# A change to a kernel

A Trainium2 kernel in Tile for eight cores. Each change is traced through the code before it is run; then its result is given, and at the end why.

## The inputs

From the reference program:

~~~python
D_MODEL = 1024
BATCH = 1
SEQ = 512
DEPTH = 1
HEAD_DIM = 64
D_MIX = D_MODEL
SWA_WIDTH = D_MIX // 2
MOBA_WIDTH = D_MIX - SWA_WIDTH
SWA_Q_HEADS = SWA_WIDTH // HEAD_DIM
SWA_KV_HEADS = 2
SWA_KV_WIDTH = SWA_KV_HEADS * HEAD_DIM
MOBA_HEADS = MOBA_WIDTH // HEAD_DIM
N_HEADS_TOTAL = SWA_Q_HEADS + MOBA_HEADS
WINDOW = 128
SWA_BLOCK = 128
MOBA_BLOCK = 256
MOBA_TOPK = 3
MOBA_QCHUNK = 32
NUM_BUCKETS = 32
MAX_DISTANCE = 1024
PLE_DIM = 256
RMS_EPS = 1e-6
IN_SPLITS = (SWA_WIDTH, SWA_KV_WIDTH, SWA_KV_WIDTH, SWA_WIDTH,
             MOBA_WIDTH, MOBA_WIDTH, MOBA_WIDTH, MOBA_WIDTH)
IN_COLS = sum(IN_SPLITS)
kernel_name = "hybrid_swa_sink_moba_t5bias_ple"
_drawn_inputs = setup_float32
def setup_float32(seed: int = 0) -> dict:
    key = jax.random.key(0)
    ks = jax.random.split(key, 12)
    f32 = jnp.float32
    return {
        "x": jax.random.normal(ks[0], (BATCH, SEQ, D_MODEL), f32),
        "p": jax.random.normal(ks[1], (DEPTH, BATCH, SEQ, PLE_DIM), f32),
        "norm_in": 1.0 + 0.02 * jax.random.normal(ks[2], (DEPTH, D_MODEL), f32),
        "w_in": jax.random.normal(ks[3], (DEPTH, D_MODEL, IN_COLS), f32) * D_MODEL ** -0.5,
        "sinks": 0.5 * jax.random.normal(ks[4], (DEPTH, SWA_Q_HEADS), f32),
        "rel_bias": 0.5 * jax.random.normal(ks[5], (NUM_BUCKETS, N_HEADS_TOTAL), f32),
        "w_out": jax.random.normal(ks[6], (DEPTH, D_MIX, D_MODEL), f32) * D_MIX ** -0.5,
        "ple_norm": 1.0 + 0.02 * jax.random.normal(ks[7], (DEPTH, D_MODEL), f32),
        "w_ple_gate": jax.random.normal(ks[8], (DEPTH, D_MODEL, D_MODEL), f32) * D_MODEL ** -0.5,
        "w_ple_proj": jax.random.normal(ks[9], (DEPTH, PLE_DIM, D_MODEL), f32) * (0.5 * PLE_DIM ** -0.5),
        "final_norm": 1.0 + 0.02 * jax.random.normal(ks[10], (D_MODEL,), f32),
    }
def setup_float32(seed=0):
    import zlib
    import numpy as np
    out = dict(_drawn_inputs(seed))
    spreads = {}
    factors = {'norm_in': 8.0,
     'sinks': 54.619,
     'ple_norm': 64.0,
     'final_norm': 8.539,
     'p': 7.411,
     'w_ple_gate': 8.0,
     'w_ple_proj': 7.444}
    for name, (base, spread) in spreads.items():
        noise = np.random.default_rng([zlib.crc32(name.encode()), seed]).standard_normal(out[name].shape)
        drawn = base * np.exp(spread * noise) if base else spread * noise
        out[name] = __import__('jax').numpy.asarray(drawn.astype(out[name].dtype))
    for name, factor in factors.items():
        out[name] = (out[name] * factor).astype(out[name].dtype)
    return out
def setup_inputs():
    return {k: jnp.asarray(v).astype(jnp.bfloat16) for k, v in setup_float32(0).items()}
~~~

## The kernel

This version passes the check below.

~~~python
import math
from contextlib import ExitStack
import numpy as np
import ml_dtypes
import concourse.bass as bass
import concourse.tile as tile
from concourse import mybir
from concourse.kernels.custom_comms.operand import get_peer_info
from concourse.libnrt import PhysicalAddress, logical_to_physical_core_id
F32 = mybir.dt.float32
BF = mybir.dt.bfloat16
F16 = mybir.dt.float16
F32R = mybir.dt.float32r
ALU = mybir.AluOpType
ACTF = mybir.ActivationFunctionType
AX = mybir.AxisListType
GROUPS = [list(range(8))]
NEG = -1.0e30
EPS = 1e-6
MS = 1.0 / 64.0
def input_shard_spec():
    return {}
def _bucket(d):
    n = max(int(d), 0)
    if n < 16:
        return n
    v = np.float32(np.log(np.float32(n) / np.float32(16))) / np.float32(math.log(1024 / 16)) * np.float32(16)
    return min(16 + int(v), 31)
def _onehots():
    oh = np.zeros((33, 1024), np.float32)
    for y in range(640):
        d = 511 - y
        if d >= 0:
            oh[_bucket(d), y] = 1.0
        else:
            oh[32, y] = NEG
    for y in range(384):
        d = 255 - y
        if 0 <= d < 128:
            oh[_bucket(d), 640 + y] = 1.0
        else:
            oh[32, 640 + y] = NEG
    return oh.astype(ml_dtypes.bfloat16)
def _consts():
    c = np.zeros((128, 256), np.float32)
    c[:, 0:128] = np.eye(128)
    c[:, 128:256] = np.eye(128)[::-1]
    return c.astype(ml_dtypes.bfloat16)
def kernel(tc, ins, outs):
    nc = tc.nc
    x = ins["x"][0]
    p = ins["p"][0][0]
    w_in = ins["w_in"][0]
    w_out = ins["w_out"][0]
    w_gate = ins["w_ple_gate"][0]
    w_proj = ins["w_ple_proj"][0]
    out = outs[0][0]
    oh_d = nc.inline_tensor(_onehots(), "bias_onehot")
    cst_d = nc.inline_tensor(_consts(), "const_mats")
    rv_d = nc.dram_tensor("rv_scratch", [1024], BF)
    engs = {mybir.EngineType.PE, mybir.EngineType.Activation, mybir.EngineType.DVE,
            mybir.EngineType.Pool, mybir.EngineType.SP}
    with (
        tc.sbuf_pool(name="sb", bufs=1) as sb,
        tc.sbuf_pool(name="att", bufs=2) as att,
        tc.psum_pool(name="ps", bufs=1) as ps,
        tc.manual_schedule(engines=engs),
        ExitStack() as stack,
    ):
        def bank(i, shape, dt, name):
            return ps.tile(shape, dt, name=name, tag="b%d" % i)
        def warm(b_, n_, w=512):
            w_ = bank(b_, [128, 512], F32, "wrm")
            for _ in range(n_):
                nc.tensor.matmul(w_[:, 0:w], zt[:, 0:128], zt[:, 0:w], start=True, stop=True)
        def hold(dma, after):
            tc.add_manual_dep(dma.ins, after.ins.name, mybir.DependencyInfo(mybir.DependencyClass.Sync, mybir.DependencyReason.DATA), reason="keep the DMA engines free for the exchange")
        tab = sb.tile([33, 16], BF, name="tab")
        nc.vector.memset(tab[:], 1.0)
        zt = sb.tile([128, 512], BF, name="zt")
        nc.vector.memset(zt[:], 0.0)
        tl = sb.tile([128, 1], F32, name="tl")
        nc.scalar.activation(tl[:], zt[:, 0:1], ACTF.Exp)
        nc.scalar.dma_start(out=tab[0:32, :], in_=ins["rel_bias"][:, :])
        oh = sb.tile([33, 1024], BF, name="oh")
        nc.scalar.dma_start(out=oh[:], in_=oh_d[:, :])
        gg = sb.tile([16, 128], BF, name="gg")
        nc.gpsimd.dma_start(out=gg[0:8, :], in_=ins["norm_in"][0].rearrange("(k p) -> k p", p=128))
        nc.gpsimd.dma_start(out=gg[8:16, :], in_=ins["ple_norm"][0].rearrange("(k p) -> k p", p=128))
        cst = sb.tile([128, 256], BF, name="cst")
        xs = sb.tile([128, 4, 1024], BF, name="xs")
        for t in range(4):
            nc.sync.dma_start(out=xs[:, t, :], in_=x[t * 128:(t + 1) * 128, :])
            if t == 0:
                nc.sync.dma_start(out=cst[:], in_=cst_d[:, :])
        pid = nc.sync.partition_id()
        warm(7, 6)
        ident = cst[:, 0:128]
        anti = cst[:, 128:256]
        pidg = nc.gpsimd.partition_id()
        tc2 = sb.tile([33, 2], BF, name="tc2")
        nc.gpsimd.tensor_copy(out=tc2[:].rearrange("p (s o) -> p s o", o=1),
                              in_=tab[:].rearrange("p (s h) -> p s h", s=2)[:, :, bass.ds(pidg, 1)])
        id32 = sb.tile([128, 128], F32, name="id32")
        nc.gpsimd.tensor_copy(out=id32[:], in_=ident)
        id16 = sb.tile([128, 128], F16, name="id16")
        nc.gpsimd.tensor_copy(out=id16[:], in_=ident)
        mhalf = sb.tile([128, 4], F32, name="mhalf")
        nc.gpsimd.memset(mhalf[:], -0.5)
        sel = sb.tile([4, 4, 128], F32R, name="sel")
        nc.gpsimd.tensor_copy(out=sel[:], in_=ident[0:4, 0:4].unsqueeze(2).broadcast_to([4, 4, 128]))
        idm = sb.tile([32, 32], BF, name="idm")
        nc.gpsimd.tensor_scalar(out=idm[:], in0=cst[0:32, 0:32], scalar1=MS, scalar2=None, op0=ALU.mult)
        sink = sb.tile([128, 8], BF, name="sink")
        nc.gpsimd.dma_start(out=sink[:], in_=ins["sinks"][0:1, :].broadcast_to([128, 8]))
        mA = [sb.tile([128, 8, 32], F16, name="mA%d" % c) for c in range(2)]
        ev = [sb.tile([128, 2, 1024], BF, name="ev%d" % c) for c in range(2)]
        cc = stack.enter_context(tc.collective(replica_groups=GROUPS, shared_outs=[t[:] for t in mA + ev], sems=7))
        W = sb.tile([128, 8, 8, 64], BF, name="W")
        SEG = [(0, 1), (1280, 1), (512, 4), (1792, 1), (768, 1), (2816, 1), (640, 4), (2304, 1)]
        def load_w(s):
            o, dv = SEG[s]
            h = pid if dv == 1 else pid // 4
            nc.sync.dma_start(
                out=W[:, :, s, :],
                in_=w_in[:, o:o + 512 // dv].rearrange("(k p) c -> p k c", p=128)[:, :, bass.ds(h * 64, 64)],
            )
        TB = sb.tile([128, 512], BF, name="TB")
        TS = sb.tile([128, 256], BF, name="TS")
        BB = sb.tile([128, 512], BF, name="BB")
        BS = sb.tile([128, 256], BF, name="BS")
        za = [sb.tile([128, 257], F32, name="za%d" % i) for i in range(2)]
        nsk = sb.tile([128, 1], F32, name="nsk")
        rvc = sb.tile([128, 8], F32, name="rvc")
        rv = sb.tile([8, 128], BF, name="rv")
        wo = sb.tile([128, 8, 1024], BF, name="wo")
        wg = sb.tile([128, 8, 1024], BF, name="wg")
        wp = sb.tile([128, 2, 1024], BF, name="wp")
        xm = sb.tile([32, 2, 1024], BF, name="xm")
        pm = sb.tile([32, 2, 256], BF, name="pm")
        fn = sb.tile([128, 256], BF, name="fn")
        xg = sb.tile([128, 8, 512], F16, name="xg")
        ss = sb.tile([128, 5], F32, name="ss")
        sqj = sb.tile([128, 1024], BF, name="sqj")
        sqj2 = sb.tile([128, 1024], BF, name="sqj2")
        rm = sb.tile([128, 4], F32, name="rm")
        r1 = sb.tile([128, 4], F32, name="r1")
        rh = sb.tile([128, 4], F32, name="rh")
        rT = sb.tile([4, 128], F32R, name="rT")
        rbc = sb.tile([128, 512], F32, name="rbc")
        gf = sb.tile([128, 16], F32, name="gf")
        xt = [bank(k, [128, 2, 512], BF, "xt%d" % k) for k in range(4)]
        def xpose(t, ks=range(8)):
            for k in ks:
                nc.tensor.transpose(xt[k // 2][:, k % 2, t * 128:(t + 1) * 128], xs[:, t, k * 128:(k + 1) * 128], ident)
        def sq_act(t, c0, c1, o):
            nc.scalar.activation(sqj[:, c0:c1], xs[:, t, c0:c1], ACTF.Square, accum_out=ss[:, o:o + 1])
        def sq_dve(t, c0, c1, o):
            nc.vector.scalar_tensor_tensor(
                out=sqj2[:, c0:c1], in0=xs[:, t, c0:c1], scalar=1.0, in1=xs[:, t, c0:c1],
                op0=ALU.mult, op1=ALU.mult, accum_out=ss[:, o:o + 1])
        xpose(0)
        sq_act(0, 0, 1024, 0)
        sq_dve(1, 0, 1024, 1)
        xpose(1)
        rvp = bank(6, [128, 8], F32, "rvp")
        for j in range(8):
            h = 1 if j < 5 else 0
            nc.tensor.matmul(rvp[:, j:j + 1], oh[:, j * 128:(j + 1) * 128], tc2[:, h:h + 1], start=(j == 0), stop=True, skip_group_check=True)
        gps = bank(4, [128, 16], BF, "gps")
        nc.tensor.transpose(gps[:], gg[:], ident[0:16, 0:16])
        nc.vector.tensor_copy(out=rvc[:], in_=rvp[:])
        nc.vector.tensor_copy(out=gf[:], in_=gps[:])
        xpose(2, range(0, 5))
        rvt = bank(5, [8, 128], F32, "rvt")
        nc.tensor.transpose(rvt[:], rvc[:], id32[:])
        nc.vector.tensor_copy(out=rv[:], in_=rvt[:])
        xpose(2, range(5, 8))
        sq_act(2, 0, 1024, 2)
        xpose(3)
        sq_dve(3, 0, 512, 3)
        sq_act(3, 512, 1024, 4)
        warm(7, 3)
        KO = [0, 2, 1, 3, 4, 6, 5, 7]
        for n_, k in enumerate(KO):
            src = xt[k // 2][:, k % 2, :]
            if k in (0, 1, 6):
                nc.scalar.activation(xg[:, k, :], src, ACTF.Copy, scale=gf[:, k:k + 1])
            else:
                nc.vector.tensor_scalar(out=xg[:, k, :], in0=src, scalar1=gf[:, k:k + 1], scalar2=None, op0=ALU.mult)
            if n_ == 1:
                nc.vector.tensor_tensor(out=ss[:, 3:4], in0=ss[:, 3:4], in1=ss[:, 4:5], op=ALU.add)
                nc.vector.tensor_scalar(out=rm[:], in0=ss[:, 0:4], scalar1=1.0 / 1024, scalar2=EPS, op0=ALU.mult, op1=ALU.add)
                nc.gpsimd.tensor_tensor(out=r1[:], in0=rm[:], in1=mhalf[:], op=ALU.pow)
                nc.gpsimd.tensor_scalar(out=nsk[:], in0=sink[:, bass.ds(pidg, 1)], scalar1=-1.0, scalar2=None, op0=ALU.mult)
                for i in range(2):
                    nc.gpsimd.tensor_copy(out=za[i][:, 256:257], in_=nsk[:])
        for s in range(5):
            load_w(s)
        nc.sync.dma_start(out=rv_d[:].rearrange("(a b) -> a b", a=8), in_=rv[:])
        for s in range(5, 6):
            load_w(s)
        rva = rv_d[:]
        nc.sync.dma_start(out=TB[:], in_=bass.AP(rva.tensor, 0, [[1, 128], [1, 512]]))
        nc.sync.dma_start(out=TS[:], in_=bass.AP(rva.tensor, 640, [[1, 128], [1, 256]]))
        for s in range(6, 8):
            load_w(s)
        big = []
        for k in range(0, 8, 2):
            for h in range(2):
                big.append(nc.sync.dma_start(
                    out=wo[h * 64:(h + 1) * 64, k:k + 2],
                    in_=w_out[h * 512 + k * 64:h * 512 + (k + 2) * 64, :].rearrange("(s p) n -> p s n", p=64),
                ))
        for k in range(8):
            big.append(nc.sync.dma_start(out=wg[:, k, :], in_=w_gate[k * 128:(k + 1) * 128, :]))
        for k in range(2):
            big.append(nc.sync.dma_start(out=wp[:, k, :], in_=w_proj[k * 128:(k + 1) * 128, :]))
        for n in range(4, len(big)):
            hold(big[n], big[n - 4])
        qT = sb.tile([128, 512], F16, name="qT")
        kT = sb.tile([128, 512], F16, name="kT")
        qps = bank(4, [128, 512], F32, "qps")
        kps = [bank(5, [128, 256], F32, "kps0"), bank(7, [128, 256], F32, "kps1")]
        for k in KO:
            nc.tensor.matmul(qps[:], W[:, k, 0:2, :].rearrange("p a b -> p (a b)"), xg[:, k, :], start=(k == KO[0]), stop=(k == KO[-1]))
            if k == KO[-2]:
                rtp = bank(6, [4, 128], F32, "rtp")
                nc.tensor.transpose(rtp[:], r1[:], id32[:])
        nc.vector.tensor_copy(out=rT[:], in_=rtp[:])
        rbp = bank(0, [128, 512], F32, "rbp")
        for c in range(2):
            for k in KO:
                nc.tensor.matmul(kps[c][:], W[:, k, 2:4, :].rearrange("p a b -> p (a b)"), xg[:, k, c * 256:(c + 1) * 256], start=(k == KO[0]), stop=(k == KO[-1]))
                if c == 0 and k == KO[3]:
                    for t in range(4):
                        nc.tensor.matmul(rbp[:, t * 128:(t + 1) * 128], sel[:, t, :], rT[:], start=True, stop=True)
                if c == 1 and k == KO[3]:
                    bsp = bank(6, [128, 256], F32, "bsp")
                    nc.tensor.matmul(bsp[:], anti, TS[:], start=True, stop=True)
                    bbp = bank(1, [128, 512], F32, "bbp")
                    nc.tensor.matmul(bbp[:], anti, TB[:], start=True, stop=True)
        nc.scalar.copy(rbc[:], rbp[:])
        nc.scalar.activation(BS[:], bsp[:], ACTF.Copy, scale=-1.0)
        nc.scalar.activation(BB[:], bbp[:], ACTF.Copy, scale=-1.0)
        nc.vector.tensor_scalar(out=rh[:], in0=r1[:], scalar1=0.5 * MS, scalar2=None, op0=ALU.mult)
        f1 = sb.tile([128, 32], F32, name="f1")
        fold = sb.tile([128, 4, 32], F32, name="fold")
        nc.vector.tensor_reduce(f1[:], ident.rearrange("p (b m) -> p m b", m=32), axis=AX.X, op=ALU.add)
        nc.gpsimd.dma_start(out=xm[:], in_=x.rearrange("(c n) f -> n c f", c=2)[bass.ds(pidg * 32, 32)])
        nc.gpsimd.dma_start(out=pm[:], in_=p.rearrange("(c n) f -> n c f", c=2)[bass.ds(pidg * 32, 32)])
        for q in range(4):
            nc.gpsimd.dma_start(
                out=fn[q * 32:(q + 1) * 32, :],
                in_=ins["final_norm"][q * 256:(q + 1) * 256].unsqueeze(0).broadcast_to([32, 256]),
            )
        nc.gpsimd.tensor_copy(out=fold[:], in_=f1[:].unsqueeze(1).broadcast_to([128, 4, 32]))
        def evac_q(c):
            cs = slice(c * 256, (c + 1) * 256)
            nc.vector.scalar_tensor_tensor(out=qT[:, cs], in0=qps[:, cs], scalar=-0.125, in1=rbc[:, cs], op0=ALU.mult, op1=ALU.mult)
        def evac_k(c):
            cs = slice(c * 256, (c + 1) * 256)
            nc.vector.tensor_tensor(out=kT[:, cs], in0=kps[c][:], in1=rbc[:, cs], op=ALU.mult)
        v = sb.tile([128, 4, 128], F16, name="v")
        g = sb.tile([128, 4, 128], F32, name="g")
        th = sb.tile([128, 4, 128], F32, name="th")
        sg = sb.tile([128, 4, 128], F32, name="sg")
        vgp = {}
        def proj(c, s, tl_=(0, 1)):
            if 0 in tl_:
                vgp[c, s] = bank(s // 2 - 2, [128, 2, 128], F32, "vg%d%d" % (c, s))
            for t in tl_:
                for k in range(8):
                    nc.tensor.matmul(
                        vgp[c, s][:, t, :], xg[:, k, (2 * c + t) * 128:(2 * c + t + 1) * 128],
                        W[:, k, s:s + 2, :].rearrange("p a b -> p (a b)"),
                        start=(k == 0 and t == 0), stop=(k == 7), skip_group_check=True,
                    )
        def half(c):
            return slice(2 * c, 2 * c + 2)
        def v_evac(c):
            nc.vector.tensor_tensor(out=v[:, half(c)], in0=vgp[c, 6][:], in1=rh[:, half(c)].unsqueeze(2).broadcast_to([128, 2, 128]), op=ALU.mult)
        def g_evac(c):
            nc.vector.tensor_tensor(out=g[:, half(c)], in0=vgp[c, 4][:], in1=r1[:, half(c)].unsqueeze(2).broadcast_to([128, 2, 128]), op=ALU.mult)
        def g_tanh(c):
            nc.scalar.activation(th[:, half(c)], g[:, half(c)], ACTF.Tanh, scale=0.5)
        def g_silu(c):
            nc.vector.scalar_tensor_tensor(out=sg[:, half(c)], in0=th[:, half(c)], scalar=1.0, in1=g[:, half(c)], op0=ALU.add, op1=ALU.mult)
        mixT = [sb.tile([128, 256], F16, name="mixT%d" % c) for c in range(2)]
        st = {}
        def lo_(i):
            return 0 if i else 128
        def scores(i):
            n = 128 * (i + 1)
            lo = lo_(i)
            Sa = bank(2 + 2 * (i % 2), [128, 256], F32, "Sa%d" % i)
            Sb = bank(3 + 2 * (i % 2), [128, 512], F32, "Sb%d" % i)
            nc.tensor.matmul(Sa[:, lo:256], qT[0:64, i * 128:(i + 1) * 128], kT[0:64, 128 * (i - 1) + lo:128 * (i + 1)], start=True, stop=True)
            nc.tensor.matmul(Sb[:, 0:n], qT[64:128, i * 128:(i + 1) * 128], kT[64:128, 0:n], start=True, stop=True)
            st[i] = dict(Sa=Sa, Sb=Sb)
            st[i]["nm"] = att.tile([128, 2], F32, name="nm")
            st[i]["sums"] = att.tile([128, 2], F32, name="sums")
        def max_a(i):
            lo = lo_(i)
            nc.vector.tensor_tensor_reduce(out=za[i % 2][:, lo:256], in0=st[i]["Sa"][:, lo:256], in1=BS[:, lo:256],
                                           scale=1.0, scalar=nsk[:], op0=ALU.add, op1=ALU.min, accum_out=st[i]["nm"][:, 0:1])
        def max_b(i):
            n = 128 * (i + 1)
            st[i]["zb"] = att.tile([128, 512], F32, name="zb")
            nc.vector.tensor_tensor_reduce(out=st[i]["zb"][:, 0:n], in0=st[i]["Sb"][:, 0:n], in1=BB[:, 512 - n:512],
                                           scale=1.0, scalar=3.0e38, op0=ALU.add, op1=ALU.min, accum_out=st[i]["nm"][:, 1:2])
        def exp_a(i):
            d, lo = st[i], lo_(i)
            d["Pa"] = att.tile([128, 257], F16, name="Pa")
            nc.scalar.activation(d["Pa"][:, lo:257], za[i % 2][:, lo:257], ACTF.Exp, bias=d["nm"][:, 0:1], scale=-1.0, accum_out=d["sums"][:, 0:1])
        def exp_b(i):
            d, n = st[i], 128 * (i + 1)
            d["Pb"] = att.tile([128, 512], F16, name="Pb")
            nc.scalar.activation(d["Pb"][:, 0:n], d["zb"][:, 0:n], ACTF.Exp, bias=d["nm"][:, 1:2], scale=-1.0, accum_out=d["sums"][:, 1:2])
        def ptrans(i):
            d = st[i]
            j0 = 0 if i else 1
            PT = bank(6 + i % 2, [128, 6, 128], F16, "PT%d" % i)
            d["PT"] = PT
            if i == 3:
                d["PT2"] = bank(0, [128, 3, 128], F16, "PTx")
            for j in range(j0, 2):
                nc.tensor.transpose(PT[:, j, :], d["Pa"][:, j * 128:(j + 1) * 128], id16[:])
            for j in range(i + 1):
                o = d["PT2"][:, j - 1, :] if i == 3 and j > 0 else PT[:, 2 + j, :]
                nc.tensor.transpose(o, d["Pb"][:, j * 128:(j + 1) * 128], id16[:])
        def pt_copy(i, act=False):
            d = st[i]
            j0, PT = (0 if i else 1), d["PT"]
            d["PTs"] = att.tile([128, 6, 128], F16, name="PTs")
            if i == 3:
                nc.scalar.copy(d["PTs"][:, 0:3, :], PT[:, 0:3, :])
                nc.vector.tensor_copy(out=d["PTs"][:, 3:6, :], in_=d["PT2"][:])
            elif act:
                nc.scalar.copy(d["PTs"][:, j0:3 + i, :], PT[:, j0:3 + i, :])
            else:
                nc.vector.tensor_copy(out=d["PTs"][:, j0:3 + i, :], in_=PT[:, j0:3 + i, :])
        def recip(i):
            d = st[i]
            d["rs"] = att.tile([128, 2], F32, name="rs")
            nc.vector.reciprocal(out=d["rs"][:], in_=d["sums"][:])
        def scale_gate(i):
            c = i // 2
            if i % 2 == 0:
                st["sgr", c] = att.tile([128, 4, 64], F32, name="sgr")
            h = 2 * (i % 2)
            nc.gpsimd.tensor_tensor(
                out=st["sgr", c][:, h:h + 2, :], in0=sg[:, i, :].rearrange("p (s d) -> p s d", s=2),
                in1=st[i]["rs"][:].unsqueeze(2).broadcast_to([128, 2, 64]), op=ALU.mult)
        def pv(i):
            d, c = st[i], i // 2
            PTs = d["PTs"]
            j0 = 0 if i else 1
            if i % 2 == 0:
                st["O", c] = bank(6, [128, 4, 64], F32, "O%d" % c)
            O = st["O", c]
            h = 2 * (i % 2)
            for j in range(j0, 2):
                nc.tensor.matmul(O[:, h, :], PTs[:, j, :], v[:, i - 1 + j, 0:64], start=(j == j0), stop=(j == 1), skip_group_check=True)
            for j in range(i + 1):
                nc.tensor.matmul(O[:, h + 1, :], PTs[:, 2 + j, :], v[:, j, 64:128], start=(j == 0), stop=(j == i), skip_group_check=True)
        def mix_(c):
            st["mix", c] = att.tile([128, 256], F16, name="mix")
            nc.vector.tensor_tensor(out=st["mix", c][:].rearrange("p (s d) -> p s d", s=4), in0=st["O", c][:], in1=st["sgr", c][:], op=ALU.mult)
        def mtrans(c):
            mT = bank(7, [128, 256], F16, "mT%d" % c)
            for i in range(2):
                nc.tensor.transpose(mT[:, i * 128:(i + 1) * 128], st["mix", c][:, i * 128:(i + 1) * 128], id16[:])
            st["last", c] = nc.vector.tensor_copy(out=mixT[c][:], in_=mT[:])
        yb = [sb.tile([128, 256], BF, name="yb%d" % c) for c in range(2)]
        pmT = sb.tile([128, 2, 2, 32], BF, name="pmT")
        s2 = {}
        def ple_t():
            pT2 = bank(2, [128, 2, 2, 32], BF, "pT2")
            for c in range(2):
                for k in range(2):
                    nc.tensor.transpose(pT2[:, c, k, :], pm[:, c, k * 128:(k + 1) * 128], ident[0:32, 0:32])
            nc.vector.tensor_copy(out=pmT[:], in_=pT2[:])
        def ple_mm(c):
            s2["pp", c] = bank(2 + c, [128, 256], F32, "pp%d" % c)
            for k in range(2):
                for q in range(4):
                    nc.tensor.matmul(s2["pp", c][q * 32:(q + 1) * 32, :], pmT[:, c, k, :], wp[:, k, q * 256:(q + 1) * 256],
                                     start=(k == 0), stop=(k == 1))
        def out_mm(c):
            px = bank(4 + c, [128, 256], F32, "px%d" % c)
            for q in range(4):
                nc.tensor.matmul(px[q * 32:(q + 1) * 32, :], idm[:], xm[:, c, q * 256:(q + 1) * 256], start=True, stop=False)
            for s in range(8):
                for q in range(4):
                    nc.tensor.matmul(px[q * 32:(q + 1) * 32, :], mA[c][:, s, :], wo[:, s, q * 256:(q + 1) * 256], start=False, stop=(s == 7))
            s2[c] = dict(px=px)
        def out_ev(c):
            px = s2[c]["px"]
            x1h = att.tile([128, 256], F16, name="x1h")
            nc.vector.tensor_copy(out=x1h[:], in_=px[:])
            sq2 = att.tile([128, 2], F32, name="sq2")
            junk = att.tile([128, 256], BF, name="junk")
            nc.scalar.activation(junk[:], x1h[:], ACTF.Square, accum_out=sq2[:, 0:1])
            s2[c].update(sq2=sq2, junk=junk, x1h=x1h)
        def norm_t(c):
            d = s2[c]
            x1p = bank(3, [128, 2, 128], F16, "x1p%d" % c)
            for j in range(2):
                nc.tensor.transpose(x1p[:, j, :], d["x1h"][:, j * 128:(j + 1) * 128], id16[:])
            d["x1T"] = att.tile([128, 2, 4, 32], F16, name="x1T")
            g2v = gf[:, 8:16].rearrange("p (q j) -> p j q", j=2).unsqueeze(3).broadcast_to([128, 2, 4, 32])
            nc.vector.tensor_tensor(out=d["x1T"][:], in0=x1p[:].rearrange("p j (q r) -> p j q r", q=4), in1=g2v, op=ALU.mult)
        def norm_r(c):
            d = s2[c]
            fp = bank(c, [128, 1], F32, "fpa%d" % c)
            nc.tensor.matmul(fp[:], fold[:].rearrange("p a b -> p (a b)"), d["sq2"][:, 0:1], start=True, stop=True)
            rm2 = att.tile([128, 1], F32, name="rm2")
            nc.vector.tensor_scalar(out=rm2[:], in0=fp[:], scalar1=4.0 / 1024, scalar2=EPS / 1024, op0=ALU.mult, op1=ALU.add)
            d["r2"] = att.tile([128, 1], F32, name="r2")
            nc.gpsimd.tensor_tensor(out=d["r2"][:], in0=rm2[:], in1=mhalf[:, 0:1], op=ALU.pow)
        def gate(c, ks):
            d = s2[c]
            if ks[0] == 0:
                d["pg"] = bank(6 + c, [128, 256], F32, "pg%d" % c)
            for k in ks:
                for q in range(4):
                    nc.tensor.matmul(d["pg"][q * 32:(q + 1) * 32, :], d["x1T"][:, k % 2, k // 2, :], wg[:, k, q * 256:(q + 1) * 256], start=(k == 0), stop=(k == 7))
        def gate_tanh(c):
            d = s2[c]
            d["tg"] = att.tile([128, 256], F32, name="tg")
            nc.scalar.activation(d["tg"][:], d["pg"][:], ACTF.Tanh, scale=d["r2"][:])
        def fin_u(c):
            d = s2[c]
            d["u"] = att.tile([128, 256], F32, name="u")
            nc.vector.scalar_tensor_tensor(out=d["u"][:], in0=d["tg"][:], scalar=1.0, in1=s2["pp", c][:], op0=ALU.add, op1=ALU.mult)
        def fin_y(c):
            d = s2[c]
            d["y"] = att.tile([128, 256], F32, name="y")
            nc.vector.scalar_tensor_tensor(out=d["y"][:], in0=d["u"][:], scalar=0.5 * MS, in1=d["px"][:], op0=ALU.mult, op1=ALU.add)
            nc.scalar.activation(d["junk"][:], d["y"][:], ACTF.Square, accum_out=d["sq2"][:, 1:2])
        def fin_f(c, eng):
            d = s2[c]
            d["yf"] = att.tile([128, 256], F32, name="yf")
            eng.tensor_tensor(out=d["yf"][:], in0=d["y"][:], in1=fn[:], op=ALU.mult)
        def fin_r(c):
            d = s2[c]
            fq = bank(c, [128, 1], F32, "fpb%d" % c)
            nc.tensor.matmul(fq[:], fold[:].rearrange("p a b -> p (a b)"), d["sq2"][:, 1:2], start=True, stop=True)
            rm3 = att.tile([128, 1], F32, name="rm3")
            nc.vector.tensor_scalar(out=rm3[:], in0=fq[:], scalar1=4.0 / 4096, scalar2=EPS / 4096, op0=ALU.mult, op1=ALU.add)
            d["r3"] = att.tile([128, 1], F32, name="r3")
            nc.gpsimd.tensor_tensor(out=d["r3"][:], in0=rm3[:], in1=mhalf[:, 0:1], op=ALU.pow)
        def fin_o(c):
            d = s2[c]
            nc.vector.tensor_scalar(out=yb[c][:], in0=d["yf"][:], scalar1=d["r3"][:], scalar2=None, op0=ALU.mult)
        def place(arm, r):
            lg = arm.logical - arm.logical % 8 + r
            return PhysicalAddress.from_phys(logical_to_physical_core_id(lg, arm.node_id_4), node_id=arm.node_id_4)
        def link(arm, r):
            return get_peer_info(place(arm, r), place(arm, 0))
        def to_root(arm, cc, c):
            r = arm.logical % 8
            to = link(arm, r)
            sem = cc.sems[2 + 2 * c + r // 4].sem
            row = r % 4 * 32
            cc.remote_dma_fused([bass.RemoteDMATransfer(dma_engine_mask=to.peer_dma_mask, pieces=[
                ([bass.Src(yb[c][q * 32:(q + 1) * 32, :])],
                 [bass.Dst(ev[c][row:row + 32, r // 4, q * 256:(q + 1) * 256], rid=to.peer_routing_id, pnc=to.peer_pid, write_sem=sem)])
                for q in range(4)])], local_sem=cc.sems[6])
        def engines(arm, r):
            return bin(link(arm, r).peer_dma_mask).count("1")
        ov = out.rearrange("(c h r) f -> c h r f", c=2, h=2)
        evac_q(0)
        evac_q(1)
        evac_k(0)
        scores(0)
        max_a(0)
        max_b(0)
        exp_a(0)
        exp_b(0)
        scores(1)
        max_a(1)
        max_b(1)
        exp_a(1)
        exp_b(1)
        evac_k(1)
        proj(0, 4)
        g_evac(0)
        g_tanh(0)
        proj(0, 6, (0,))
        ptrans(0)
        pt_copy(0)
        g_silu(0)
        recip(0)
        scale_gate(0)
        proj(0, 6, (1,))
        ptrans(1)
        pt_copy(1, act=True)
        recip(1)
        scale_gate(1)
        v_evac(0)
        scores(2)
        max_a(2)
        exp_a(2)
        max_b(2)
        exp_b(2)
        pv(0)
        pv(1)
        mix_(0)
        scores(3)
        max_a(3)
        exp_a(3)
        max_b(3)
        exp_b(3)
        ptrans(2)
        recip(2)
        proj(1, 4)
        g_evac(1)
        g_tanh(1)
        mtrans(0)
        cc.remote_dma_broadcast_einops(mA[0][:], mixT[0][:], remote_sem=cc.sems[0], rearrange="R p (S t) -> S p R t")
        pt_copy(2)
        g_silu(1)
        recip(3)
        scale_gate(2)
        scale_gate(3)
        proj(1, 6)
        ptrans(3)
        v_evac(1)
        pt_copy(3)
        warm(2, 1)
        pv(2)
        pv(3)
        mix_(1)
        mtrans(1)
        cc.remote_dma_broadcast_einops(mA[1][:], mixT[1][:], remote_sem=cc.sems[1], rearrange="R p (S t) -> S p R t")
        ple_t()
        cc.wait_inc(cc.sems[0], 16, acquire=[mA[0][:]])
        out_mm(0)
        out_ev(0)
        warm(0, 2)
        norm_t(0)
        cc.wait_inc(cc.sems[1], 16, acquire=[mA[1][:]])
        out_mm(1)
        out_ev(1)
        norm_r(0)
        gate(0, range(3))
        norm_t(1)
        gate(0, range(3, 8))
        gate_tanh(0)
        norm_r(1)
        gate(1, range(4))
        ple_mm(0)
        gate(1, range(4, 8))
        gate_tanh(1)
        ple_mm(1)
        fin_u(0)
        fin_y(0)
        fin_u(1)
        fin_y(1)
        fin_f(0, nc.gpsimd)
        fin_r(0)
        fin_f(1, nc.vector)
        fin_o(0)
        for arm in tc.SwitchCoreId([mybir.EngineType.Pool], n=256):
            to_root(arm, cc, 0)
        fin_r(1)
        fin_o(1)
        for arm in tc.SwitchCoreId([mybir.EngineType.Pool, mybir.EngineType.SP, mybir.EngineType.Activation], n=256):
            to_root(arm, cc, 1)
            if arm.logical % 8 == 0:
                for c in range(2):
                    for h in range(2):
                        cc.wait_inc(cc.sems[2 + 2 * c + h], sum(engines(arm, h * 4 + r) for r in range(4)), acquire=[ev[c][:, h, :]])
                        (nc.sync, nc.scalar)[h].dma_start(out=ov[c][h], in_=ev[c][:, h, :])
            cc.wait_inc(cc.sems[6], 2 * engines(arm, arm.logical % 8), acquire_for_writing=[yb[0][:], yb[1][:]], block_collective=True)
~~~

## The check

Each version is built for the chip and then run in the instruction-level simulator with its race detector on. The run must end, and the outputs must be finite and agree with the reference within bounds. A version can fail by a data race, a semaphore race, a deadlock, NaN or inf, wrong values, a read of memory that it has not written, or a refusal by the build. The simulator fills memory that was never written with NaN and refuses most reads of bytes that still belong to an earlier tile. Tile gives a tile its slot at its first write; tiles of one tag take their slots in the order in which the code first writes them, while other ready work may be reordered; a deadlock over slots is found when the kernel is built.

## Change 1, to the kernel above

~~~diff
--- before.py
+++ after.py
@@ -146,6 +146,7 @@
         rm = sb.tile([128, 4], F32, name="rm")
         r1 = sb.tile([128, 4], F32, name="r1")
         rh = sb.tile([128, 4], F32, name="rh")
+        rg = sb.tile([128, 4], F32, name="rg")
         rT = sb.tile([4, 128], F32R, name="rT")
         rbc = sb.tile([128, 512], F32, name="rbc")
         gf = sb.tile([128, 16], F32, name="gf")
@@ -175,6 +176,7 @@
         rvt = bank(5, [8, 128], F32, "rvt")
         nc.tensor.transpose(rvt[:], rvc[:], id32[:])
         nc.vector.tensor_copy(out=rv[:], in_=rvt[:])
+        nc.gpsimd.dma_start(out=rv_d[:].rearrange("(a b) -> a b", a=8), in_=rv[:])
         xpose(2, range(5, 8))
         sq_act(2, 0, 1024, 2)
         xpose(3)
@@ -197,13 +199,10 @@
                     nc.gpsimd.tensor_copy(out=za[i][:, 256:257], in_=nsk[:])
         for s in range(5):
             load_w(s)
-        nc.sync.dma_start(out=rv_d[:].rearrange("(a b) -> a b", a=8), in_=rv[:])
-        for s in range(5, 6):
-            load_w(s)
         rva = rv_d[:]
         nc.sync.dma_start(out=TB[:], in_=bass.AP(rva.tensor, 0, [[1, 128], [1, 512]]))
         nc.sync.dma_start(out=TS[:], in_=bass.AP(rva.tensor, 640, [[1, 128], [1, 256]]))
-        for s in range(6, 8):
+        for s in range(5, 8):
             load_w(s)
         big = []
         for k in range(0, 8, 2):
@@ -216,16 +215,16 @@
             big.append(nc.sync.dma_start(out=wg[:, k, :], in_=w_gate[k * 128:(k + 1) * 128, :]))
         for k in range(2):
             big.append(nc.sync.dma_start(out=wp[:, k, :], in_=w_proj[k * 128:(k + 1) * 128, :]))
-        for n in range(4, len(big)):
-            hold(big[n], big[n - 4])
+        for n in range(3, len(big)):
+            hold(big[n], big[n - 3])
         qT = sb.tile([128, 512], F16, name="qT")
         kT = sb.tile([128, 512], F16, name="kT")
-        qps = bank(4, [128, 512], F32, "qps")
-        kps = [bank(5, [128, 256], F32, "kps0"), bank(7, [128, 256], F32, "kps1")]
+        qps = bank(7, [128, 512], F32, "qps")
+        kps = [bank(5, [128, 256], F32, "kps0"), bank(6, [128, 256], F32, "kps1")]
         for k in KO:
             nc.tensor.matmul(qps[:], W[:, k, 0:2, :].rearrange("p a b -> p (a b)"), xg[:, k, :], start=(k == KO[0]), stop=(k == KO[-1]))
             if k == KO[-2]:
-                rtp = bank(6, [4, 128], F32, "rtp")
+                rtp = bank(4, [4, 128], F32, "rtp")
                 nc.tensor.transpose(rtp[:], r1[:], id32[:])
         nc.vector.tensor_copy(out=rT[:], in_=rtp[:])
         rbp = bank(0, [128, 512], F32, "rbp")
@@ -236,7 +235,7 @@
                     for t in range(4):
                         nc.tensor.matmul(rbp[:, t * 128:(t + 1) * 128], sel[:, t, :], rT[:], start=True, stop=True)
                 if c == 1 and k == KO[3]:
-                    bsp = bank(6, [128, 256], F32, "bsp")
+                    bsp = bank(4, [128, 256], F32, "bsp")
                     nc.tensor.matmul(bsp[:], anti, TS[:], start=True, stop=True)
                     bbp = bank(1, [128, 512], F32, "bbp")
                     nc.tensor.matmul(bbp[:], anti, TB[:], start=True, stop=True)
@@ -244,6 +243,7 @@
         nc.scalar.activation(BS[:], bsp[:], ACTF.Copy, scale=-1.0)
         nc.scalar.activation(BB[:], bbp[:], ACTF.Copy, scale=-1.0)
         nc.vector.tensor_scalar(out=rh[:], in0=r1[:], scalar1=0.5 * MS, scalar2=None, op0=ALU.mult)
+        nc.vector.tensor_scalar(out=rg[:], in0=r1[:], scalar1=0.5, scalar2=None, op0=ALU.mult)
         f1 = sb.tile([128, 32], F32, name="f1")
         fold = sb.tile([128, 4, 32], F32, name="fold")
         nc.vector.tensor_reduce(f1[:], ident.rearrange("p (b m) -> p m b", m=32), axis=AX.X, op=ALU.add)
@@ -262,7 +262,6 @@
             cs = slice(c * 256, (c + 1) * 256)
             nc.vector.tensor_tensor(out=kT[:, cs], in0=kps[c][:], in1=rbc[:, cs], op=ALU.mult)
         v = sb.tile([128, 4, 128], F16, name="v")
-        g = sb.tile([128, 4, 128], F32, name="g")
         th = sb.tile([128, 4, 128], F32, name="th")
         sg = sb.tile([128, 4, 128], F32, name="sg")
         vgp = {}
@@ -280,12 +279,11 @@
             return slice(2 * c, 2 * c + 2)
         def v_evac(c):
             nc.vector.tensor_tensor(out=v[:, half(c)], in0=vgp[c, 6][:], in1=rh[:, half(c)].unsqueeze(2).broadcast_to([128, 2, 128]), op=ALU.mult)
-        def g_evac(c):
-            nc.vector.tensor_tensor(out=g[:, half(c)], in0=vgp[c, 4][:], in1=r1[:, half(c)].unsqueeze(2).broadcast_to([128, 2, 128]), op=ALU.mult)
         def g_tanh(c):
-            nc.scalar.activation(th[:, half(c)], g[:, half(c)], ACTF.Tanh, scale=0.5)
+            for t in range(2):
+                nc.scalar.activation(th[:, 2 * c + t], vgp[c, 4][:, t, :], ACTF.Tanh, scale=rg[:, 2 * c + t:2 * c + t + 1])
         def g_silu(c):
-            nc.vector.scalar_tensor_tensor(out=sg[:, half(c)], in0=th[:, half(c)], scalar=1.0, in1=g[:, half(c)], op0=ALU.add, op1=ALU.mult)
+            nc.vector.scalar_tensor_tensor(out=sg[:, half(c)], in0=th[:, half(c)], scalar=1.0, in1=vgp[c, 4][:], op0=ALU.add, op1=ALU.mult)
         mixT = [sb.tile([128, 256], F16, name="mixT%d" % c) for c in range(2)]
         st = {}
         def lo_(i):
@@ -320,10 +318,10 @@
         def ptrans(i):
             d = st[i]
             j0 = 0 if i else 1
-            PT = bank(6 + i % 2, [128, 6, 128], F16, "PT%d" % i)
+            PT = bank((6, 7, 7, 2)[i], [128, 6, 128], F16, "PT%d" % i)
             d["PT"] = PT
             if i == 3:
-                d["PT2"] = bank(0, [128, 3, 128], F16, "PTx")
+                d["PT2"] = bank(3, [128, 3, 128], F16, "PTx")
             for j in range(j0, 2):
                 nc.tensor.transpose(PT[:, j, :], d["Pa"][:, j * 128:(j + 1) * 128], id16[:])
             for j in range(i + 1):
@@ -349,15 +347,17 @@
             if i % 2 == 0:
                 st["sgr", c] = att.tile([128, 4, 64], F32, name="sgr")
             h = 2 * (i % 2)
+            st[i]["rq"] = att.tile([128, 2], F32, name="rq")
+            nc.gpsimd.tensor_tensor(out=st[i]["rq"][:], in0=st[i]["rs"][:], in1=r1[:, i:i + 1].broadcast_to([128, 2]), op=ALU.mult)
             nc.gpsimd.tensor_tensor(
                 out=st["sgr", c][:, h:h + 2, :], in0=sg[:, i, :].rearrange("p (s d) -> p s d", s=2),
-                in1=st[i]["rs"][:].unsqueeze(2).broadcast_to([128, 2, 64]), op=ALU.mult)
+                in1=st[i]["rq"][:].unsqueeze(2).broadcast_to([128, 2, 64]), op=ALU.mult)
         def pv(i):
             d, c = st[i], i // 2
             PTs = d["PTs"]
             j0 = 0 if i else 1
             if i % 2 == 0:
-                st["O", c] = bank(6, [128, 4, 64], F32, "O%d" % c)
+                st["O", c] = bank(6 + c, [128, 4, 64], F32, "O%d" % c)
             O = st["O", c]
             h = 2 * (i % 2)
             for j in range(j0, 2):
@@ -368,7 +368,7 @@
             st["mix", c] = att.tile([128, 256], F16, name="mix")
             nc.vector.tensor_tensor(out=st["mix", c][:].rearrange("p (s d) -> p s d", s=4), in0=st["O", c][:], in1=st["sgr", c][:], op=ALU.mult)
         def mtrans(c):
-            mT = bank(7, [128, 256], F16, "mT%d" % c)
+            mT = bank(6, [128, 256], F16, "mT%d" % c)
             for i in range(2):
                 nc.tensor.transpose(mT[:, i * 128:(i + 1) * 128], st["mix", c][:, i * 128:(i + 1) * 128], id16[:])
             st["last", c] = nc.vector.tensor_copy(out=mixT[c][:], in_=mT[:])
@@ -472,64 +472,57 @@
             return bin(link(arm, r).peer_dma_mask).count("1")
         ov = out.rearrange("(c h r) f -> c h r f", c=2, h=2)
         evac_q(0)
-        evac_q(1)
         evac_k(0)
         scores(0)
-        max_a(0)
-        max_b(0)
-        exp_a(0)
-        exp_b(0)
         scores(1)
-        max_a(1)
-        max_b(1)
-        exp_a(1)
-        exp_b(1)
+        for i in range(2):
+            max_a(i)
+            exp_a(i)
+            max_b(i)
+            exp_b(i)
+        evac_q(1)
         evac_k(1)
         proj(0, 4)
-        g_evac(0)
         g_tanh(0)
-        proj(0, 6, (0,))
+        proj(0, 6)
         ptrans(0)
         pt_copy(0)
-        g_silu(0)
-        recip(0)
-        scale_gate(0)
-        proj(0, 6, (1,))
+        scores(2)
         ptrans(1)
         pt_copy(1, act=True)
-        recip(1)
-        scale_gate(1)
-        v_evac(0)
-        scores(2)
         max_a(2)
         exp_a(2)
+        scores(3)
+        v_evac(0)
         max_b(2)
         exp_b(2)
-        pv(0)
-        pv(1)
-        mix_(0)
-        scores(3)
+        recip(0)
+        recip(1)
+        g_silu(0)
+        scale_gate(0)
+        scale_gate(1)
         max_a(3)
         exp_a(3)
         max_b(3)
         exp_b(3)
+        proj(1, 4)
+        pv(0)
+        pv(1)
+        mix_(0)
+        proj(1, 6)
         ptrans(2)
         recip(2)
-        proj(1, 4)
-        g_evac(1)
         g_tanh(1)
         mtrans(0)
         cc.remote_dma_broadcast_einops(mA[0][:], mixT[0][:], remote_sem=cc.sems[0], rearrange="R p (S t) -> S p R t")
+        v_evac(1)
         pt_copy(2)
         g_silu(1)
         recip(3)
         scale_gate(2)
         scale_gate(3)
-        proj(1, 6)
         ptrans(3)
-        v_evac(1)
         pt_copy(3)
-        warm(2, 1)
         pv(2)
         pv(3)
         mix_(1)
~~~

### Trace

1. Hunks in order.
 - New tile `rg` [128,4] F32.
 - The `rv_d` store moves from the SP queue, after `load_w(4)`, to the Pool queue, right after `rv` is written.
 - `TB` and `TS` loads now precede `load_w(5)`.
 - The `hold` distance goes from 4 to 3.
 - `qps` goes to b7, `kps1` to b6, `rtp` and `bsp` to b4.
 - `rg = 0.5*r1` on DVE. `g` and `g_evac` go; tanh and silu read `vgp[c, 4]` in PSUM.
 - PT0..PT3 go to b6, b7, b7, b2 and PTx to b3; O1 goes to b7, `mT` to b6.
 - New att tag `rq`, with a Pool multiply by `r1`.
 - The main sequence is reordered and `warm(2, 1)` dropped.

2. `rv_d` store. It reads `rv`, and the line above, `nc.vector.tensor_copy(out=rv[:], in_=rvt[:])`, writes it. Can the Pool queue block itself here? `rv` comes through `rvt`, `rvc`, `rvp` and `tc2`; `tc2` is an earlier Pool copy. The later Pool `pow` waits on DVE work that does not need the store. No cycle.

3. Does anything order the `TB` read after the store, now that they are on different queues? The Trainium skill's DMA page says that two DMAs on one queue are not ordered when one reads what the other writes; a completion semaphore is needed. So the old SP placement gave no order by itself, and the race-checked version needed a tracked dependency on tensor `rv_d`. The read is still built from `rva.tensor`, the same handle, and is still traced after the store. The dependency is write-then-read on the same bytes: elements 0 to 638 for `TB`, 640 to 1022 for `TS`, all inside the stored 1024. The tracker's code is not printed, so a small risk remains.

4. `hold`: `big` has 8 + 8 + 2 = 18 entries. n = 3 waits on 0, n = 10 on 7, n = 17 on 14. All edges point backwards on SP.

5. PSUM tags, one slot each. A new tile must be first written after all uses of the previous one.
 - b0: xt0, rbp, vg04, vg14, then the late wrm/fpa0/fpb0. vg04 is last read by `g_silu(0)`, before `proj(1, 4)`; vg14 by `g_silu(1)`, before the late tiles.
 - b1: xt1, bbp, vg06, vg16. `v_evac(0)` precedes `proj(1, 6)`.
 - b2: xt2, Sa0, Sa2, PT3, pT2, pp0. `max_a(0)` precedes `scores(2)`, `max_a(2)` precedes `ptrans(3)`, `pt_copy(3)` precedes `ple_t`.
 - b3: xt3, Sb0, Sb2, PTx, x1p0, x1p1, pp1. `max_b(2)` precedes `ptrans(3)`.
 - b4: gps, rtp, bsp, Sa1, Sa3, px0. The `gf` copy precedes rtp, the `rT` copy precedes bsp, the `BS` copy precedes `scores(1)`, `max_a(1)` precedes `scores(3)`.
 - b5: rvt, kps0, Sb1, Sb3, px1. `evac_k(0)` precedes `scores(1)`.
 - b6: rvp, kps1, PT0, O0, mT0, mT1, pg0. `evac_k(1)` precedes `ptrans(0)`, `pt_copy(0)` precedes `pv(0)`, `mix_(0)` precedes `mtrans(0)`.
 - b7: wrm, wrm, qps, PT1, PT2, O1, pg1. `evac_q(1)` precedes `ptrans(1)`, `pt_copy(1)` precedes `ptrans(2)`, `pt_copy(2)` precedes `pv(2)`.
 No tag has a backward edge.

6. Open accumulation groups: rtp in b4 is written while qps is open in b7; bsp in b4 and bbp in b1 while kps1 is open in b6; rbp in b0 while kps0 is open in b5. All are distinct banks, so no start flag clears a live group. Within O0 and O1 each group finishes before the next starts.

7. Reordered scores. `scores(0)` and `scores(1)` read `qT` columns 0..255 and `kT` columns 0..255, written by `evac_q(0)` and `evac_k(0)`. `scores(2)` and `scores(3)` come after `evac_q(1)` and `evac_k(1)`. Nothing is read unwritten. `za[0]` is reused by `max_a(2)` after `exp_a(0)`, a tracked WAR.

8. Att tags with two slots. `nm`: nm2 is first written at `max_a(2)`, after `exp_b(0)`. `zb`, `Pa` and `Pb` for i = 2 and 3 follow `exp_b(0)`, `exp_b(1)`, `ptrans(0)`, `ptrans(1)`. PTs2 follows `pv(0)`, PTs3 `pv(1)`. rs2 at `recip(2)` follows `scale_gate(0)`; rq2 follows rq0's reader.

9. `sums` is different. sums0 and sums1 hold both slots; sums2 is first written by `exp_a(2)` on ACT, yet sums0's last reader `recip(0)` now comes later in the text, after `exp_b(2)`. Is this a cycle? ACT stops at `exp_a(2)` until DVE runs `recip(0)`. DVE work ahead of it: `max_a(2)`, `v_evac(0)`, `max_b(2)`.
 - `max_a(2)` needs Sa2, za[0] and an `nm` slot, all free after earlier ACT work.
 - `v_evac(0)` needs vg06 from `proj(0, 6)`, issued on PE before.
 - `max_b(2)` needs Sb2 from `scores(2)` and a `zb` slot freed by `exp_b(0)`. It writes `nm[:, 1:2]`, while `exp_a(2)` reads `nm[:, 0:1]`: disjoint bytes.
 `recip(0)` then needs only sums0, filled by `exp_b(0)`. PE's `scores(2)` and `scores(3)` need no ACT work at or after `exp_a(2)`.

10. So the wait runs one way, ACT on DVE. The slot is taken at the first write and other engines' ready work can go ahead, so the release is reached. It would be circular only if allocation followed the text across all engines, or if `nm` were tracked as a whole; neither is printed. sums3 at `exp_a(3)` comes after `recip(1)`.

11. Gate arithmetic. Before: g = raw·r1, th = tanh(0.5·g), sg = (th+1)·g. Now th = tanh(raw·rg) with rg = 0.5·r1, sg = (th+1)·raw, and `rq` = rs·r1 for tile i restores r1. The indices `2*c+t` and `i` match. All F32, so values agree to rounding.

12. Operand rules. The tanh takes a [128,1] SBUF scale and reads PSUM on ACT, which is legal. `g_silu` has one PSUM input, `vgp`, within the one-PSUM-input limit for VectorE. The Pool multiplies touch only SBUF. ACT and DVE both read b0, but `g_silu` waits for `th`. `pt_copy(3)` uses ACT on b2 and DVE on b3, different banks.

13. `rg` is written before `g_tanh`, and no later line names `g`. Space shrinks by about 2 KiB for `g`, against 16 bytes each for `rg` and the two `rq` slots before padding.

14. Later chain: `pv(0)` has PTs0 and `v` from `v_evac(0)`; `pv(2)` and `pv(3)` follow `v_evac(1)`. `mtrans(0)` precedes the first broadcast of `mixT[0]`. Semaphore counts are untouched.

15. Weighing: the riskiest new item is the `sums` slot, closed by `recip(0)` standing on DVE behind only work independent of `exp_a(2)`; next is the `rv_d` store, closed by the shared handle. No certain fault was found. The forecast is a pass, with a slot deadlock as the main alternative.

Verdict before the run: it passes the check (chance of passing: 77 in 100).

### Result

The version passed the check.

## Why change 1 passed

A near version deadlocked:

~~~text
concourse.bass_interp.DeadlockException: Deadlock detected!
Tile Sa1_359 (needed by I-361, InstMatmult from kernel.py::296) is waiting for a slot of tag 'b4' of pool 'ps' (bufs=1); all of that tag's slots are held by qps_289.
If the tiles on a line above must be live at the same time, raise bufs= for their tag or give some of them another tag.
Core 0, ins I-362, InstMatmult from kernel.py::297 deadlocked waiting for instruction I-361, InstMatmult from kernel.py::296 to start in instruction I-362
Core 0, ins I-372, InstCustomDveAnt from kernel.py::303 deadlocked waiting for instruction I-361, InstMatmult from kernel.py::296 to complete in instruction I-372
[cut]
~~~

From that version to this one:

~~~diff
--- before.py
+++ after.py
@@ -220,10 +220,10 @@
         qT = sb.tile([128, 512], F16, name="qT")
         kT = sb.tile([128, 512], F16, name="kT")
-        qps = bank(4, [128, 512], F32, "qps")
-        kps = [bank(5, [128, 256], F32, "kps0"), bank(7, [128, 256], F32, "kps1")]
+        qps = bank(7, [128, 512], F32, "qps")
+        kps = [bank(5, [128, 256], F32, "kps0"), bank(6, [128, 256], F32, "kps1")]
         for k in KO:
             nc.tensor.matmul(qps[:], W[:, k, 0:2, :].rearrange("p a b -> p (a b)"), xg[:, k, :], start=(k == KO[0]), stop=(k == KO[-1]))
             if k == KO[-2]:
-                rtp = bank(6, [4, 128], F32, "rtp")
+                rtp = bank(4, [4, 128], F32, "rtp")
                 nc.tensor.transpose(rtp[:], r1[:], id32[:])
         nc.vector.tensor_copy(out=rT[:], in_=rtp[:])
@@ -236,5 +236,5 @@
                         nc.tensor.matmul(rbp[:, t * 128:(t + 1) * 128], sel[:, t, :], rT[:], start=True, stop=True)
                 if c == 1 and k == KO[3]:
-                    bsp = bank(6, [128, 256], F32, "bsp")
+                    bsp = bank(4, [128, 256], F32, "bsp")
                     nc.tensor.matmul(bsp[:], anti, TS[:], start=True, stop=True)
                     bbp = bank(1, [128, 512], F32, "bbp")
~~~

The riskiest spot is the delayed `evac_q(1)`. The changed sequence runs `scores(0)`, `scores(1)`, then `max_a`, `exp_a`, `max_b`, `exp_b` for i = 0 and 1, and only then `evac_q(1)`, which is the last reader of `qps`. Each PSUM tag has one slot. `scores(1)` writes `Sa1` into `bank(2 + 2 * (i % 2), ...)`, which is b4.

The near version kept `qps = bank(4, ...)`. Its message says `Sa1` waits for b4, held by `qps_289`, and I-372, a DVE instruction, waits on the stalled matmul I-361. I-372 is `max_a(1)`: kernel.py::303 is seven lines below the `Sa` matmul at 296, where the printed code has the `tensor_tensor_reduce` of `max_a`, and it waits on the matmul into `Sa1`. DVE is in the `tc.manual_schedule` set, and `evac_q(1)` stands behind `max_a(1)` there, so `qps` is never released.

`qps = bank(7, ...)` removes that. The next b7 tile is `PT1`, first written in `ptrans(1)`, after `evac_q(1)`. On b4, `Sa1` now follows `bsp`, whose reader, the `BS` copy on ACT, comes before `scores(1)`. `kps1` on b6 is followed by `PT0`, after `evac_k(1)`.

The kernel before the change also held `qps` in b4. There `evac_q(1)` stood before `scores(0)`, which protected it. The rule, from the message and the code: a single slot's last reader must not stand behind work that needs the next tile.

On a chip. No chip run of this version is shown, and a pass in the simulator leaves that open.

The trace in hindsight. The forecast was right. Step 5 decided it: its b4 line ends `qps` out of the way ("the `BS` copy precedes `scores(1)`") and its b7 line gives "`evac_q(1)` precedes `ptrans(1)`".

The b1 list in step 5 leaves out `fpa1` and `fpb1`, which come after `v_evac(1)`.

Steps 3, 9 and 10 rested on builder behaviour that is not printed. For this program the pass settles that the `rv_d` store and loads draw no race report, and that the `sums` slot and the two `nm` columns form no cycle.

To carry over. When a PSUM tile's last reader is moved later in a kernel with fixed engine order, list the next tile of its one-slot tag and check that its first write, and everything that needs it, does not stand before that reader.
